# A change to a kernel

A Trainium2 kernel in raw Bass. Each change is traced through the code before it is run; then its result is given, and at the end why.

## The inputs

From the reference program:

~~~python
D_MODEL = 1024
BATCH = 1
SEQ = 256
DEPTH = 1
HEAD_DIM = 64
N_HEADS_MOBA = 8
N_HEADS_FOX = 8
MOBA_WIDTH = N_HEADS_MOBA * HEAD_DIM
FOX_WIDTH = N_HEADS_FOX * HEAD_DIM
MIX_WIDTH = MOBA_WIDTH + FOX_WIDTH
IN_WIDTH = 3 * MOBA_WIDTH + 3 * FOX_WIDTH + N_HEADS_FOX
MOBA_BLOCK = 256
MOBA_TOPK = 3
MOBA_QCHUNK = 64
FOX_QBLOCK = 128
N_BUCKETS = 32
MAX_DISTANCE = 128
N_MEM = 256
XATTN_HEADS = 4
XATTN_HEAD_DIM = D_MODEL // XATTN_HEADS
PEER_HEADS = 8
PEER_NKEYS = 128
PEER_N_EXPERTS = PEER_NKEYS * PEER_NKEYS
PEER_TOPK = 16
PEER_DKEY = 128
PEER_TOKEN_CHUNK = 128
EPS = 1e-6
NEG_INF = -1e30
kernel_name = "hymba_moba_fox_peer_layer"
_drawn_inputs = setup_inputs
def setup_inputs(seed: int = 0) -> dict:
    key = jax.random.key(seed)
    ks = jax.random.split(key, 24)
    nrm = lambda k, shape, s: jax.random.normal(k, shape, jnp.float32) * s
    gain = lambda k, shape: 1.0 + 0.01 * jax.random.normal(k, shape, jnp.float32)
    L = DEPTH
    return {
        "x": nrm(ks[0], (BATCH, SEQ, D_MODEL), 1.0),
        "mem": nrm(ks[1], (BATCH, N_MEM, D_MODEL), 1.0),
        "norm_mix": gain(ks[2], (L, D_MODEL)),
        "w_in": nrm(ks[3], (L, D_MODEL, IN_WIDTH), D_MODEL ** -0.5),
        "b_forget": 2.0 + 0.1 * jax.random.normal(ks[4], (L, N_HEADS_FOX), jnp.float32),
        "rel_bias": nrm(ks[5], (N_BUCKETS, N_HEADS_MOBA), 0.5),
        "g_moba_out": gain(ks[6], (L, MOBA_WIDTH)),
        "g_fox_out": gain(ks[7], (L, FOX_WIDTH)),
        "w_out": nrm(ks[8], (L, MIX_WIDTH, D_MODEL), MIX_WIDTH ** -0.5),
        "norm_xattn": gain(ks[9], (L, D_MODEL)),
        "norm_mem": gain(ks[10], (L, D_MODEL)),
        "w_xq": nrm(ks[11], (L, D_MODEL, D_MODEL), D_MODEL ** -0.5),
        "w_xk": nrm(ks[12], (L, D_MODEL, D_MODEL), D_MODEL ** -0.5),
        "w_xv": nrm(ks[13], (L, D_MODEL, D_MODEL), D_MODEL ** -0.5),
        "w_xo": nrm(ks[14], (L, D_MODEL, D_MODEL), D_MODEL ** -0.5),
        "norm_ffn": gain(ks[15], (L, D_MODEL)),
        "w_peer_query": nrm(ks[16], (L, D_MODEL, PEER_HEADS * PEER_DKEY), D_MODEL ** -0.5),
        "peer_subkeys_1": nrm(ks[17], (L, PEER_HEADS, PEER_NKEYS, PEER_DKEY // 2), (PEER_DKEY // 2) ** -0.5),
        "peer_subkeys_2": nrm(ks[18], (L, PEER_HEADS, PEER_NKEYS, PEER_DKEY // 2), (PEER_DKEY // 2) ** -0.5),
        "peer_expert_down": nrm(ks[19], (L, PEER_N_EXPERTS, D_MODEL), D_MODEL ** -0.5),
        "peer_expert_up": nrm(ks[20], (L, PEER_N_EXPERTS, D_MODEL), PEER_HEADS ** -0.5),
        "norm_final": gain(ks[21], (D_MODEL,)),
    }
def setup_inputs(seed=0):
    import zlib
    import numpy as np
    out = dict(_drawn_inputs(seed))
    spreads = {}
    factors = {'norm_mix': 3.129,
     'g_moba_out': 5.164,
     'g_fox_out': 5.415,
     'norm_xattn': 8.0,
     'norm_mem': 8.0,
     'norm_ffn': 35.944,
     'norm_final': 30.019}
    for name, (base, spread) in spreads.items():
        noise = np.random.default_rng([zlib.crc32(name.encode()), seed]).standard_normal(out[name].shape)
        drawn = base * np.exp(spread * noise) if base else spread * noise
        out[name] = __import__('jax').numpy.asarray(drawn.astype(out[name].dtype))
    for name, factor in factors.items():
        out[name] = (out[name] * factor).astype(out[name].dtype)
    return out
~~~

## The kernel

This version passes the check below. Parts that the changes do not touch are left out, as marked.

~~~python
import math
from contextlib import ExitStack
import numpy as np
import concourse.bass as bass
from concourse import mybir
P = 128
D = 1024
SEQ = 256
T = SEQ // P
M = 256
KC = D // P
HD = 64
NH = 8
BLK = 512
XH_N, XHD = 4, 256
PH, PK = 8, 16
NKEY = 128
N_BUCKETS, MAX_DISTANCE = 32, 128
EPS = 1e-6
NEG = -1e30
W_SLOTS = 6
MEM_SLOT = 5
HC = BLK // 2
NS = 6
NB = 2
RINGS = ((0, 6), (48, 8), (80, 10), (100, 12))
RING = RINGS[-1][1]
SIDE_END = 148
LAG = 4
SPT = PH * PK
FDIST = 384
# ... lines 32 to 45 left out
def hybrid_layer(nc, A, out, bias_scratch):
    f32, i32, u32, f32r = mybir.dt.float32, mybir.dt.int32, mybir.dt.uint32, mybir.dt.float32r
    ALU, ACT, AX = mybir.AluOpType, mybir.ActivationFunctionType, mybir.AxisListType
    expert_rows = A["expert_rows"]
    blocks = []
    for name, cols in (("w_in", 6), ("w_xk", 2), ("w_xv", 2), ("w_out", 2), ("w_xq", 2), ("w_xo", 2)):
        blocks += [(name, b) for b in range(cols)]
    SLOT = dict(zip(blocks, (0, 1, 2, 3, 4, 0, 1, 2, 3, 4, 0, 1, 2, 3, 4, MEM_SLOT)))
    NTH = {key: [k for k in blocks if SLOT[k] == SLOT[key]].index(key) + 1 for key in blocks}
    BEFORE = {key: [k for k in blocks if SLOT[k] == SLOT[key]][NTH[key] - 2] for key in blocks if NTH[key] > 1}
    halves = [(name, b, i) for name, b in blocks if name in ("w_xk", "w_xv", "w_in") for i in range(2)]
    HN = {key: q for q, key in enumerate(halves)}
    def half_job(q):
        name, b, i = halves[q]
        return {"w_xk": ("mK", b, i), "w_xv": ("mV", b, i), "w_in": ("winv" if i == 0 else "wina", b, i)}[name]
    def HN_of(st):
        return HN[({"mK": "w_xk", "mV": "w_xv"}[st[0]], st[1], st[2])]
    def quarters(name, t, i):
        return [(name, t, i, part) for part in range(4)]
    def high(q):
        return [("high", q, 0)] if q < len(halves) else []
    def low(q):
        return [("low", q, 0)] if q < len(halves) else []
    def head(t, h):
        return ([("PT", t, h)], [("S", t, h + 2)] if h + 2 < 2 * NH else [], [("O", t, h - 1)] if h else [])
    def whole_head(t, h):
        return sum(head(t, h), [])
    W_HALVES = 12
# ... lines 74 to 99 left out
    wout, xq = [quarters("wout", 0, b) for b in range(2)], [quarters("xq", 0, b) for b in range(2)]
    last = quarters(*half_job(len(halves) - 1))
# ... lines 102 to 105 left out
    for part in range(4):
# ... lines 107 to 117 left out
             ("pT", 0, 1), ("start", 0, 0), ("wq_first", 0, 0), ("sc_first", 0, 0), ("sc_first", 0, 1),
             ("y_start", 0, 1), ("root_p", 0, 0), ("top", 0, 0)]
    main += rest[1] + rest[0]
    slots = [((0, 0, 1, 2), ("wq", 0, 0)), (3, ("sc", 0, 0)), (3, ("sc", 0, 1)), ((11, 14, 16, 18), ("wq", 0, 1)), (12, ("root_x", 1, 0)),
             (13, ("xT", 1, 0)), (13, ("xT", 1, 1)), (16, ("rstd_x", 1, 0)), (23, ("sc", 0, 2)), (24, ("sc", 0, 3)),
             ((28, 31, 33, 36), ("xq", 1, 0)), ((38, 41, 43, 46), ("xq", 1, 1))]
    for h in range(XH_N):
# ... lines 125 to 128 left out
              (97, ("root_p", 1, 0)), (100, ("rstd_p", 1, 0)), ((101, 103, 105, 107), ("wq", 1, 0)),
              (111, ("sc", 1, 0)), (112, ("sc", 1, 1)), ((130, 132, 135, 137), ("wq", 1, 1)),
              (141, ("sc", 1, 2)), (142, ("sc", 1, 3))]
    HURRIED = (("wq", 0, 0), ("sc", 0, 0), ("sc", 0, 1))
    OWN = ("root_x", "rstd_x", "xnorm", "square_p", "root_p", "rstd_p")
    def after_slot(n, products):
        own = []
        for i, (at, st) in enumerate(slots):
            if products and isinstance(at, tuple):
                own += [(i, st + (part,)) for part, when in enumerate(at) if when == n]
            elif products:
                own += [(i, st + (None,))] if at == n else []
            else:
                last = at[-1] if isinstance(at, tuple) else at
                own += [(i, st)] if (last if st[0] in OWN else last + (1 if st in HURRIED else LAG)) == n else []
        own.sort(key=lambda e: (e[1][0] in ("xPT",), e[0]))
        return [st for _, st in own]
    def buffer(n):
        since, size = [r for r in RINGS if r[0] <= n][-1]
        return (n - since) % size
    def users(n):
        return [m for m in range(n) if buffer(m) == buffer(n)]
    FREED_BY = {2: ("wout", 1, 1), 4: ("wout", 1, 0), 6: ("xq", 1, 1), 8: ("xO", 1, XH_N - 1), 10: ("xo", 1, 1)}
    def block_heads(t, b):
        return range(1 if t == 0 and b == 0 else 4 * b, 4 * b + 4)
    TOP = ("keys", "key places", "keys out", "more keys", "more key places", "candidates", "sums", "sum places",
           "sums out", "more sums", "more sum places", "pairs", "ones", "picks", "experts", "gates")
    CHOICE = ("pairs", "ones", "picks", "experts")
    FIRST_TOP = TOP[:8] + tuple("first " + part for part in CHOICE) + TOP[8:11] + tuple(
        "last " + part for part in CHOICE) + TOP[15:]
    top_at = {}
    for H in range(1, T * PH):
        for j, part in enumerate(TOP):
            if H in (1, PH):
                n = (5 if H == 1 else SPT - 11) + j // 2
            elif H in (2, 4, PH + 1, PH + 2):
                n = {2: 13, 4: 41, PH + 1: SPT - 3, PH + 2: SPT + 9}[H] + 3 * j // 4
            else:
                n = (H - 1) * PK - (7 if H < 4 else 10) + j
            top_at.setdefault(n, []).append((part, H))
    def whole(steps, part):
        return [st[:3] for st in steps if len(st) == 3 or st[3] in (None, part)]
# ... lines 171 to 174 left out
    v_jobs = [st for st in ordered if st not in m_jobs and
              st[0] in ("gains", "memT", "hT", "forget", "skT", "winv", "S", "oT", "wout", "xT", "xO", "xo")]
    a_jobs = [st for st in ordered if st not in m_jobs and
              st[0] in ("bias", "wina", "PT", "xS", "xPT", "xq", "pT", "wq", "sc", "wq_first", "sc_first")]
    MN = {key: n for n, key in enumerate(m_jobs)}
    VN = {key: n for n, key in enumerate(v_jobs)}
    AN = {key: n for n, key in enumerate(a_jobs)}
    ctx = ExitStack()
    with ctx:
        def sb(name, shape, dt=f32):
            return ctx.enter_context(nc.sbuf_tensor(name, shape, dt))
        def pb(name, shape, dt=f32):
            return ctx.enter_context(nc.psum_tensor(name, shape, dt))
        def sem(name):
            return ctx.enter_context(nc.semaphore(name))
        first = ExitStack()
        with first:
            W_r, SPARE_r, QKVB_r, XH_r, SG_r, diag_r = [
                first.enter_context(nc.sbuf_tensor(name + "_r", shape, f32r))
                for name, shape in (("weights", [P, W_SLOTS, KC * BLK]), ("spare", [P, 4, D]), ("qkvb", [P, 8, D]),
                                    ("x_and_h", [P, T, 2, D]), ("scaled_gffn", [P, 2, D]), ("diag", [P, NS, P]))]
        W = sb("weights", [P, W_SLOTS, KC * BLK])
        SPARE = sb("spare", [P, 4, D])
        QKVB = sb("qkvb", [P, 8, D])
        XH = sb("x_and_h", [P, T, 2, D])
        SG = sb("scaled_gffn", [P, 2, D])
        diag = sb("diag", [P, NS, P])
        Q = QKVB[:, 0:2, :].rearrange("p t (c x) -> p t c x", c=KC)
        K = QKVB[:, 2:4, :].rearrange("p t (c x) -> p t c x", c=KC)
        V = QKVB[:, 4:6, :]
        B = QKVB[:, 6:8, :].rearrange("p a (h x) -> p (a h) x", h=4)
        X = [XH[:, t, 0, :] for t in range(T)]
        HTpage = [XH[:, t, 1, :] for t in range(T)]
        HT = [h.rearrange("p (c x) -> p c x", c=KC) for h in HTpage]
        KM = sb("mem_k", [P, KC, M])
        VM = sb("mem_v", [P, 2, D])
        XS = SG[:, 0, :]
        XQ = XS[:, :].rearrange("p (c x) -> p c x", c=KC)
        gffn = SG[:, 1, :]
        ident = sb("ident", [P, P])
        FM = sb("fox_mask", [P, SEQ])
        Ssb = sb("s_sb", [P, 2, SEQ])
        both = sb("probs_and_t", [P, 4, SEQ])
        Pr, PT = both[:, 0:2, :], both[:, 2:4, :]
        XPr = sb("x_probs", [P, 2, M])
        XPT = sb("x_probs_t", [P, 2, M])
        skT = sb("subkeys_t", [P, PH, NKEY])
# ... lines 222 to 238 left out
        kv = sb("key_vals", [P, 2, PK])
        ku = sb("key_idx", [P, 2, PK], u32)
        kf = sb("key_idx_f", [P, 2, PK])
        tv = sb("top_vals", [P, PK])
        pos = sb("top_pos", [P, PK], u32)
        pab = sb("pos_ab", [P, 2, PK], u32)
        pabf = sb("pos_ab_f", [P, 2, PK])
        hot = sb("one_hot", [P, 2, PK, PK])
        iota16 = sb("iota16", [P, PK])
        picked = sb("picked", [P, 2, PK])
        tneg = sb("top_neg", [P, 1])
        texp = sb("top_exp", [P, PK])
        tsum = sb("top_sum", [P, 1])
        tinv = sb("top_inv", [P, 1])
        IDX = sb("expert_idx", [P, 3, PK], i32)
        GATE = sb("gates", [P, 3, PK])
# ... lines 255 to 259 left out
        cand = Ssb[:, 0, :]
        sc = Ssb[:, 1, :].rearrange("p (a x) -> p a x", a=2)
        ROWS = [QKVB[:, 2 * i:2 * i + 2, :].rearrange("p a x -> p (a x)") for i in range(NB)]
# ... lines 263 to 266 left out
        def wslot(name, b):
            return SLOT[(name, b)]
        def wblk(name, b):
            return W[:, wslot(name, b), :].rearrange("p (k c) -> p k c", k=KC)
        SALL = [XH[:, 0, :, :].rearrange("p a x -> p (a x)"), W[:, wslot("w_xq", 1), 0:2 * D]]
        QR = [XS[:, :].rearrange("p (h x) -> p h x", h=PH),
# ... lines 273 to 277 left out
        YS = X
# ... lines 279 to 285 left out
        def half_block(q, of):
            wname, b, half = halves[q]
            return of[:, wslot(wname, b), :].rearrange("p (k c) -> p k c", k=KC)[:, :, half * HC:(half + 1) * HC]
# ... lines 289 to 294 left out
        YP = [y, v_pair]
        HP = [hp, a_pair]
        v_full, v_free = sem("v_full"), sem("v_free")
        a_full, a_free = sem("a_full"), sem("a_free")
# ... lines 299 to 318 left out
        top_in, top_exp, idx_ready, gate_ready = sem("top_in"), sem("top_e"), sem("idx_ready"), sem("gate_ready")
# ... lines 320 to 323 left out
        w_done, hp_ready, top_ch = sem("w_done"), sem("hp_ready"), sem("top_ch")
        out_ready, out_done = sem("out_ready"), sem("out_done")
        def bank_of(key):
            if key in MN:
                return mb[MN[key] % 2]
            return vb[VN[key] % 2] if key in VN else ab[AN[key] % 2]
        def full(key):
            if key in MN:
                return m_full, MN[key] + 1
            return (v_full, VN[key] + 1) if key in VN else (a_full, AN[key] + 1)
        def freed(key):
            if key in MN:
                by_vector = key[0] == "wout"
                return (m_added if by_vector else m_free,
                        len([k for k in m_jobs[:MN[key] + 1] if (k[0] == "wout") == by_vector]))
            return (v_free, VN[key] + 1) if key in VN else (a_free, AN[key] + 1)
        roots = [st for st in ordered if st[0] in ("root_m", "root_h", "o_root", "root_x", "root_p")]
        roots += [("root_y", 0, 0), ("root_y", 1, 0)]
        BY_STEPS = [st for st in roots if st[1] == 1 and st[0] in ("root_x", "root_p")] + [("root_y", 0, 0)]
        SUMS = {key: n + 1 for n, key in enumerate(roots)}
        SQ = {key: n + 1 for n, key in enumerate(st for st in roots if st not in BY_STEPS)}
        scales = [st for st in whole(main, 3) + [st for _, st in slots]
                  if st[0] in ("scale_m", "scale_h", "o_scale")]
        XN = {key: n + 1 for n, key in enumerate(scales)}
        SN = {key[1:]: n for n, key in enumerate(st for st in main if st[0] == "S")}
        def col(name, t, i):
            return {"root_m": i, "root_h": 2 + t, "o_root": 4 + 2 * t + i, "root_x": 8 + 2 * t,
                    "root_p": 9 + 2 * t, "root_y": 12 + t}[name]
# ... lines 352 to 354 left out
        def rms(name, t):
            return stat[:, col(name, t, 0):col(name, t, 0) + 1]
        MEM = [MEMS[:, 0, m, :] for m in range(2)]
        MEMT = [MEMS[:, 1, m, :].rearrange("p (c x) -> p c x", c=KC) for m in range(2)]
        block = ctx.enter_context(nc.Block())
        def load_gain(engine, r):
            name, lo, n = (("norm_mix", 0, 8), ("g_moba_out", 8, 4), ("g_fox_out", 12, 4), ("norm_xattn", 16, 8),
                           ("norm_mem", 24, 8), ("norm_ffn", 32, 8))[r]
            engine.dma_start(grow[lo:lo + n, :], A[name][0].rearrange("(k p) -> k p", p=P)).then_inc(ld_gain, 16)
        @block.sync
        def _(sp):
            def used_up(name, b):
                if name == "w_out":
                    return full(("wout", 1, b))
                return full(({"w_xk": "mK", "w_xv": "mV", "w_in": "wina"}[name], b, 1))
            def load_block(name, b):
                key = (name, b)
                if key in BEFORE:
                    sp.wait_ge(*used_up(*BEFORE[key]))
                src = A[name][0].rearrange("(k p) c -> p k c", p=P)[:, :, b * BLK:(b + 1) * BLK]
                sp.dma_start(W[:, SLOT[key], :].rearrange("p (k c) -> p k c", k=KC), src)\
                    .then_inc(w_full[SLOT[key]], 16)
# ... lines 377 to 432 left out
            def link(ins, n):
                ins.then_inc(pool_ch, 1)
                pool.wait_ge(pool_ch, n)
# ... lines 436 to 459 left out
        def _(act):
# ... lines 461 to 465 left out
            def square(key, src, junk):
                norm_n[0] += 1
                n = col(*key)
                nc.scalar.activation(junk, src, ACT.Square, scale=D ** -0.5 if key in BY_STEPS else 1.0,
                                     accum_out=stat[:, n:n + 1]).then_inc(sum_done, 1)
            def root(key, src, junk, width):
                square(key, src, junk)
                root_of_sum(key, width)
            def root_of_sum(key, width):
                n = col(*key)
                if key in BY_STEPS:
                    return
                act.wait_ge(sum_done, norm_n[0])
                nc.scalar.activation(stat[:, n:n + 1], stat[:, n:n + 1], ACT.Sqrt, bias=eps[:, 0:1],
                                     scale=1.0 / width).then_inc(sq_done, 1)
            def job(key):
                act.wait_ge(*full(key))
                return bank_of(key)
            def step(name, t, i):
# ... lines 485 to 567 left out
                elif name == "xS":
# ... lines 569 to 571 left out
                    nc.scalar.activation(XPr[:, n % 2, :], src[:, 0:M], ACT.Exp, bias=xnmx[:, n % 2:n % 2 + 1],
                                         scale=rms("root_x", t),
                                         accum_out=xsum[:, n % 2:n % 2 + 1]).then_inc(a_free, 1)
                elif name == "xPT":
                    src = job(key)
                    act.copy(XPT[:, i % 2, :], src[:, 0:M]).then_inc(a_free, 1)
                elif name == "square_p":
                    act.wait_ge(v_free, VN[("xo", t, 1)] + 1)
                    square(("root_p", t, 0), X[t], XS[:, :])
                elif name == "root_p":
                    root_of_sum(key, D)
                elif name in ("wq", "wq_first"):
                    src = job(key)
                    if name == "wq_first":
                        act.wait_ge(sum_done, norm_n[0])
                    hs = block_heads(t, i) if name == "wq" else range(1)
                    lo, hi = hs[0], hs[-1] + 1
                    act.copy(QR[t][:, lo:hi, :], src[:, (lo - 4 * i) * P:(hi - 4 * i) * P]
                             .rearrange("p (c x) -> p c x", x=P)).then_inc(freed(key)[0], 1)
                elif name in ("sc", "sc_first"):
                    src = job(key)
                    if t == 0:
                        act.wait_ge(hp_ready, 1)
                    dst = SALL[t].rearrange("p (h s x) -> p h s x", s=2, x=NKEY)
                    b = i // 2
                    hs = block_heads(t, b) if name == "sc" else range(1)
                    lo, hi = hs[0], hs[-1] + 1
                    act.copy(dst[:, lo:hi, i % 2, :], src[:, (lo - 4 * b) * NKEY:(hi - 4 * b) * NKEY]
                             .rearrange("p (h x) -> p h x", x=NKEY)).then_inc(freed(key)[0], 1)
            def top_softmax(H):
                act.wait_ge(top_in, H + 1)
                nc.scalar.activation(texp[:], tv[:], ACT.Exp, bias=tneg[:, 0:1], scale=rms("root_p", H // PH),
                                     accum_out=tsum[:, 0:1])\
                    .then_inc(top_exp, 1)
            def weight(n):
                i, H, k = n % NS, n // PK, n % PK
# ... lines 608 to 636 left out
        def _(dve):
            chain = [0]
            def link(ins):
                ins.then_inc(dve_ch, 1)
                chain[0] += 1
                dve.wait_ge(dve_ch, chain[0])
            def job(key):
                dve.wait_ge(*full(key))
                return bank_of(key)
            def rstd(key):
                c = col(*key)
                if key in BY_STEPS:
                    return rsqrt_by_steps(key, stat[:, c:c + 1])
                dve.wait_ge(sq_done, SQ[key])
                link(nc.vector.reciprocal(stat[:, c:c + 1], stat[:, c:c + 1]))
                return stat[:, c:c + 1]
# ... lines 653 to 667 left out
            def gained(key, half, dst, c0):
                src = job(key)
                gain = gcol[:, c0 + 4 * half:c0 + 4 * half + 4].unsqueeze(2).broadcast_to([P, 4, P])
                nc.vector.tensor_tensor(dst[:, 4 * half:4 * half + 4, :],
                                        src[:, :].rearrange("p (c x) -> p c x", c=4),
                                        gain, ALU.mult).then_inc(freed(key)[0], 1)
            def step(name, t, i):
                key = (name, t, i)
                if name == "top":
                    dve.wait_ge(io_ready, 1)
                    dve.wait_ge(a_free, AN[("sc_first", 0, 1)] + 1)
                    for part in FIRST_TOP:
                        if part == "sums out":
                            rstd(("root_p", 0, 0))
                        top_part(part, 0)
                if name == "gains":
                    src = job(key)
                    nc.vector.tensor_copy(gcol[:, :], src[:, 0:40]).then_inc(v_free, 1)
                    dve.wait_ge(v_free, VN[key] + 1)
                elif name == "scale_m":
                    r = rstd(("root_m", 0, i))
                    nc.vector.tensor_scalar(MEM[i], MEM[i], r, None, ALU.mult).then_inc(xs_done, 1)
                elif name == "scale_h":
                    r = rstd(("root_h", t, 0))
# ... lines 692 to 796 left out
                    nc.vector.tensor_scalar(m, m, rms("root_x", t), None, ALU.mult).then_inc(xmax, 1)
# ... lines 798 to 809 left out
                elif name == "start":
                    dve.wait_ge(*freed(("xq", 0, 1)))
                    dve.wait_ge(ld_gffn, 16)
                    nc.vector.tensor_tensor(HP[0][:, :], X[0], gffn[:, :], ALU.mult).then_inc(hp_ready, 1)
            top_n = [0]
            def t_mark(ins):
                ins.then_inc(top_ch, 1)
                top_n[0] += 1
                return top_n[0]
            def after(k):
                dve.wait_ge(top_ch, k)
            top_mark = {}
            def top_part(part, H):
                H3, scores = H % 3, static_scores(H)
                lo = 8 if part.startswith("more") else 0
                ks = slice(0, PK)
                if part.startswith(("first", "last")):
                    ks = slice(0, 8) if part.startswith("first") else slice(8, PK)
                    part = part.split()[1]
                nk = ks.stop - ks.start
                side = [sc[:, s, :] if lo else scores[:, s * NKEY:(s + 1) * NKEY] for s in range(2)]
                if part in ("keys", "more keys"):
                    if lo == 0:
# ... lines 833 to 858 left out
                elif part in ("sum places", "more sum places"):
# ... lines 860 to 862 left out
                    if lo:
                        nc.vector.tensor_scalar(tneg[:, 0:1], tv[:, 0:1], -1.0, rms("root_p", H // PH),
                                                ALU.mult, ALU.mult).then_inc(top_in, 1)
                elif part == "sums out":
                    after(top_mark["sum places"])
                    top_mark[part] = t_mark(nc.vector.match_replace(cand[:, :], tv[:, 0:8], cand[:, :], -3e38))
                elif part == "pairs":
                    after(top_mark["sum places"])
                    t_mark(nc.vector.tensor_scalar(pab[:, 0, ks], pos[:, ks], 4, None, ALU.logical_shift_right))
                    after(t_mark(nc.vector.tensor_scalar(pab[:, 1, ks], pos[:, ks], 15, None, ALU.bitwise_and)))
                    top_mark[part] = t_mark(nc.vector.tensor_copy(pabf[:, :, ks], pab[:, :, ks]))
                elif part == "ones":
                    after(top_mark["pairs"])
                    for s in range(2):
                        top_mark[part] = t_mark(nc.vector.tensor_tensor(
                            hot[:, s, ks, :], pabf[:, s, ks].unsqueeze(2).broadcast_to([P, nk, PK]),
                            iota16[:, :].unsqueeze(1).broadcast_to([P, nk, PK]), ALU.is_equal))
                elif part == "picks":
                    after(top_mark["ones"])
                    for s in range(2):
                        top_mark[part] = t_mark(nc.vector.tensor_tensor(
                            hot[:, s, ks, :], hot[:, s, ks, :],
                            kf[:, s, :].unsqueeze(1).broadcast_to([P, nk, PK]), ALU.mult))
                elif part == "experts":
                    after(top_mark["picks"])
                    after(t_mark(nc.vector.tensor_reduce(picked[:, :, ks], hot[:, :, ks, :], AX.X, ALU.add)))
                    nc.vector.scalar_tensor_tensor(out=IDX[:, H3, ks], in0=picked[:, 0, ks], scalar=float(NKEY),
                                                   in1=picked[:, 1, ks], op0=ALU.mult, op1=ALU.add)\
                        .then_inc(idx_ready, 1)
                elif part == "gates":
                    dve.wait_ge(top_exp, H + 1)
                    after(t_mark(nc.vector.reciprocal(tinv[:, :], tsum[:, :])))
                    nc.vector.tensor_scalar(GATE[:, H3, :], texp[:, :], tinv[:, 0:1], None, ALU.mult)\
                        .then_inc(gate_ready, 1)
                    dve.sem_clear(top_ch)
            def static_scores(H):
                return SALL[H // PH][:, (H % PH) * 2 * NKEY:(H % PH + 1) * 2 * NKEY]
            def dot(n):
                i, rows = n % NS, ROWS[buffer(n)][:, 0:D]
                dve.wait_ge(row_in[buffer(n)], 16 * (len(users(n)) + 1))
                if n >= NS:
                    dve.wait_ge(gelu_done, n - NS + 1)
                nc.vector.tensor_tensor_reduce(out=rows, in0=HP[n // SPT][:, :], in1=rows,
                                               scale=1.0, scalar=0.0, op0=ALU.mult, op1=ALU.add,
                                               accum_out=dots[:, i:i + 1]).then_inc(dot_done, 1)
            def start_second():
                dve.wait_ge(a_free, len(a_jobs))
                nc.vector.tensor_tensor(HP[1][:, :], X[1], gffn[:, :], ALU.mult).then_inc(hp_ready, 1)
            def finish(t, rows):
                r = rstd(("root_y", t, 0))
                dve.wait_ge(ld_gfin, 16)
                nc.vector.scalar_tensor_tensor(out=YS[t], in0=rows, scalar=r, in1=gfin,
                                               op0=ALU.mult, op1=ALU.mult).then_inc(out_ready, 1)
            for st in whole(main, 3):
                step(*st)
            scores_from = {1: ("sc", 0, 1), 4: ("sc", 0, 3), PH: ("sc", 1, 1), PH + 4: ("sc", 1, 3)}
            for n in range(T * SPT):
                if n == SPT:
                    start_second()
                if n % SPT == 0:
                    dve.wait_ge(hp_ready, n // SPT + 1)
                dot(n)
                if n < SIDE_END:
                    for st in after_slot(n, False):
                        step(*st)
                for part, H in top_at.get(n, []):
                    if part == "keys" and H in scores_from:
                        dve.wait_ge(*freed(scores_from[H]))
                    top_part(part, H)
                if n == SPT + NS:
# ... lines 933 to 936 left out
        def _(pe):
            def bank_for(key):
                before = MN if key in MN else VN if key in VN else AN
                jobs = m_jobs if key in MN else v_jobs if key in VN else a_jobs
                if before[key] >= 2:
                    pe.wait_ge(*freed(jobs[before[key] - 2]))
                return bank_of(key)
            def weights(name, b):
                pe.wait_ge(w_full[SLOT[(name, b)]], 16 * NTH[(name, b)])
                return wblk(name, b)
            def transposes(key, rows, half):
                bank = bank_for(key)
                for c in range(4):
                    k = 4 * half + c
                    ins = nc.tensor.transpose(bank[:, c * P:(c + 1) * P], rows[:, k * P:(k + 1) * P], ident[:, :])
                ins.then_inc(full(key)[0], 1)
            def product(bank, lo, n, lhs, rhs, chunks=KC, some=None):
                for k in some or range(chunks):
                    ins = nc.tensor.matmul(bank[:, lo:lo + n], lhs(k), rhs(k), start=(k == 0), stop=(k == chunks - 1))
                return ins
            def split_product(bank, lo, n, a_high, a_low, b_high, b_low, some=range(KC), first=False):
                for k in some:
                    if first and k % 4 == 0:
                        pe.wait_ge(first_low, k // 4 + 1)
                        pe.wait_ge(hl_ready, T * (k // 4 + 1))
                    for p, (a, b) in enumerate(((a_high, b_high), (a_high, b_low), (a_low, b_high))):
                        ins = nc.tensor.matmul(bank[:, lo:lo + n], a(k), b(k),
                                               start=(k == 0 and p == 0), stop=(k == KC - 1 and p == 2))
                return ins
            def h_high(k):
                return HH_r[:, :, k * P:(k + 1) * P]
            def h_low(k):
                return HL_r[:, :, k * P:(k + 1) * P]
            def mem_high(k):
                return MH_r[:, :, k * P:(k + 1) * P]
            def mem_low(k):
                return ML_r[:, :, k * P:(k + 1) * P]
# ... lines 974 to 986 left out
            def quarter(part):
                return range(4) if part is None else range(part, part + 1)
            def step(name, t, i, part=None):
# ... lines 990 to 1123 left out
                elif name == "pT":
                    pe.wait_ge(*freed(("xo", t, i)))
                    transposes(key, X[t], i)
                elif name == "y_start":
                    pe.wait_ge(*freed(("xo", t, i)))
                    pe.wait_ge(o_raw, 2 * T)
                    y_start(t, i)
                elif name in ("wq", "wq_first"):
                    w, bank = w_query[i], bank_of(key)
                    if begins:
                        pe.wait_ge(ld_query[i], 16)
                        pe.wait_ge(*freed(("pT", t, 0 if name == "wq_first" else 1)))
                        if key == late_query[0]:
                            pe.wait_ge(dot_done, SPT)
                        bank_for(key)
                    if name == "wq_first":
                        product(bank, 0, P, lambda k: w[:, k, 0:P], lambda k: HT[t][:, k, :], some=range(4))
                        pe.wait_ge(*freed(("pT", t, 1)))
                        ins = product(bank, 0, P, lambda k: w[:, k, 0:P], lambda k: HT[t][:, k, :], some=range(4, KC))
                    for c in quarter(part) if name == "wq" else []:
                        if 4 * i + c in block_heads(t, i):
                            ins = product(bank, c * P, P, lambda k: w[:, k, c * P:(c + 1) * P],
                                          lambda k: HT[t][:, k, :])
                    if ends:
                        ins.then_inc(full(key)[0], 1)
                elif name in ("sc", "sc_first"):
                    quad, lo = i // 2, (i % 2) * HD
                    pe.wait_ge(*freed(("wq" if name == "sc" else "wq_first", t, quad)))
                    bank = bank_for(key)
                    for h in block_heads(t, quad) if name == "sc" else range(1):
                        hh = h - 4 * quad
                        ins = nc.tensor.matmul(bank[:, hh * NKEY:(hh + 1) * NKEY], QR[t][lo:lo + HD, h, :],
                                               skT[lo:lo + HD, h, :], start=True, stop=True)
                    ins.then_inc(full(key)[0], 1)
            def y_start(t, b):
                nc.tensor.matmul(YP[t][:, b * BLK:(b + 1) * BLK], ident[:, :], X[t][:, b * BLK:(b + 1) * BLK],
                                 start=True, stop=False)
            def up(n, i, r, t, last):
                pe.wait_ge(diag_done, n + 1)
                for b in range(2):
                    ins = nc.tensor.matmul(YP[t][:, b * BLK:(b + 1) * BLK], diag[:, i, :],
                                           ROWS[r][:, D + b * BLK:D + (b + 1) * BLK], start=False, stop=last)
                ins.then_inc(up_used, 1)
            def flat_up(n):
                up(n, n % NS, buffer(n), n // SPT, n % SPT == SPT - 1)
            def warm(products):
                for _ in range(products):
                    nc.tensor.matmul(y[:, 0:P], ident[:, :], ident[:, :], start=True, stop=True)
# ... lines 1172 to 1195 left out
INPUTS = ["x", "mem", "norm_mix", "w_in", "b_forget", "rel_bias", "g_moba_out", "g_fox_out", "w_out", "norm_xattn",
          "norm_mem", "w_xq", "w_xk", "w_xv", "w_xo", "norm_ffn", "w_peer_query", "peer_subkeys_1",
          "peer_subkeys_2", "peer_expert_down", "peer_expert_up", "norm_final"]
def kernel(**inputs):
# ... lines 1200 to 1208 left out
    for key, a in arrays.items():
        aps[key[3:]] = nc.dram_tensor(key, a.shape, mybir.dt.from_np(a.dtype), kind="ExternalInput").ap()
    out = nc.dram_tensor("out", (1, SEQ, D), mybir.dt.float32, kind="ExternalOutput").ap()
    bias_scratch = nc.dram_tensor("bias_scratch", (NH, P, FDIST), mybir.dt.float32).ap()
# ... lines 1213 to 1216 left out
~~~

## The check

Each version is built for the chip and then run in the instruction-level simulator with its race detector on. The run must end, and the outputs must be finite and agree with the reference within bounds. A version can fail by a data race, a semaphore race, a deadlock, NaN or inf, wrong values, a read of memory that it has not written, or a refusal by the build. The simulator fills memory that was never written with NaN and refuses most reads of bytes that still belong to an earlier tile.

## Change 1, to the kernel above

~~~diff
--- before.py
+++ after.py
@@ -118,7 +118,8 @@
              ("pT", 0, 1), ("start", 0, 0), ("wq_first", 0, 0), ("sc_first", 0, 0), ("sc_first", 0, 1),
              ("y_start", 0, 1), ("root_p", 0, 0), ("top", 0, 0)]
     main += rest[1] + rest[0]
-    slots = [((0, 0, 1, 2), ("wq", 0, 0)), (3, ("sc", 0, 0)), (3, ("sc", 0, 1)), ((11, 14, 16, 18), ("wq", 0, 1)), (12, ("root_x", 1, 0)),
+    slots = [(0, ("wq_next", 0, 0)), (1, ("sc_next", 0, 0)), (1, ("sc_next", 0, 1)), ((4, 4, 4, 7), ("wq", 0, 0)),
+             (9, ("sc", 0, 0)), (9, ("sc", 0, 1)), ((11, 14, 16, 18), ("wq", 0, 1)), (12, ("root_x", 1, 0)),
              (13, ("xT", 1, 0)), (13, ("xT", 1, 1)), (16, ("rstd_x", 1, 0)), (23, ("sc", 0, 2)), (24, ("sc", 0, 3)),
              ((28, 31, 33, 36), ("xq", 1, 0)), ((38, 41, 43, 46), ("xq", 1, 1))]
     for h in range(XH_N):
@@ -129,7 +130,7 @@
               (97, ("root_p", 1, 0)), (100, ("rstd_p", 1, 0)), ((101, 103, 105, 107), ("wq", 1, 0)),
               (111, ("sc", 1, 0)), (112, ("sc", 1, 1)), ((130, 132, 135, 137), ("wq", 1, 1)),
               (141, ("sc", 1, 2)), (142, ("sc", 1, 3))]
-    HURRIED = (("wq", 0, 0), ("sc", 0, 0), ("sc", 0, 1))
+    HURRIED = (("wq_next", 0, 0), ("sc_next", 0, 0), ("sc_next", 0, 1), ("wq", 0, 0), ("sc", 0, 0), ("sc", 0, 1))
     OWN = ("root_x", "rstd_x", "xnorm", "square_p", "root_p", "rstd_p")
     def after_slot(n, products):
         own = []
@@ -149,18 +150,19 @@
     def users(n):
         return [m for m in range(n) if buffer(m) == buffer(n)]
     FREED_BY = {2: ("wout", 1, 1), 4: ("wout", 1, 0), 6: ("xq", 1, 1), 8: ("xO", 1, XH_N - 1), 10: ("xo", 1, 1)}
-    def block_heads(t, b):
-        return range(1 if t == 0 and b == 0 else 4 * b, 4 * b + 4)
+    def block_heads(name, t, b):
+        if name.endswith("_first"):
+            return range(1)
+        if name.endswith("_next"):
+            return range(1, 2)
+        return range(2 if t == 0 and b == 0 else 4 * b, 4 * b + 4)
     TOP = ("keys", "key places", "keys out", "more keys", "more key places", "candidates", "sums", "sum places",
            "sums out", "more sums", "more sum places", "pairs", "ones", "picks", "experts", "gates")
-    CHOICE = ("pairs", "ones", "picks", "experts")
-    FIRST_TOP = TOP[:8] + tuple("first " + part for part in CHOICE) + TOP[8:11] + tuple(
-        "last " + part for part in CHOICE) + TOP[15:]
     top_at = {}
     for H in range(1, T * PH):
         for j, part in enumerate(TOP):
             if H in (1, PH):
-                n = (5 if H == 1 else SPT - 11) + j // 2
+                n = (4 if H == 1 else SPT - 11) + j // 2
             elif H in (2, 4, PH + 1, PH + 2):
                 n = {2: 13, 4: 41, PH + 1: SPT - 3, PH + 2: SPT + 9}[H] + 3 * j // 4
             else:
@@ -175,7 +177,8 @@
     v_jobs = [st for st in ordered if st not in m_jobs and
               st[0] in ("gains", "memT", "hT", "forget", "skT", "winv", "S", "oT", "wout", "xT", "xO", "xo")]
     a_jobs = [st for st in ordered if st not in m_jobs and
-              st[0] in ("bias", "wina", "PT", "xS", "xPT", "xq", "pT", "wq", "sc", "wq_first", "sc_first")]
+              st[0] in ("bias", "wina", "PT", "xS", "xPT", "xq", "pT", "wq", "sc", "wq_first", "sc_first",
+                                                                "wq_next", "sc_next")]
     MN = {key: n for n, key in enumerate(m_jobs)}
     VN = {key: n for n, key in enumerate(v_jobs)}
     AN = {key: n for n, key in enumerate(a_jobs)}
@@ -580,21 +583,25 @@
                     square(("root_p", t, 0), X[t], XS[:, :])
                 elif name == "root_p":
                     root_of_sum(key, D)
-                elif name in ("wq", "wq_first"):
+                elif name in ("wq", "wq_first", "wq_next"):
                     src = job(key)
                     if name == "wq_first":
                         act.wait_ge(sum_done, norm_n[0])
-                    hs = block_heads(t, i) if name == "wq" else range(1)
+                    hs = block_heads(name, t, i)
                     lo, hi = hs[0], hs[-1] + 1
                     act.copy(QR[t][:, lo:hi, :], src[:, (lo - 4 * i) * P:(hi - 4 * i) * P]
                              .rearrange("p (c x) -> p c x", x=P)).then_inc(freed(key)[0], 1)
-                elif name in ("sc", "sc_first"):
+                elif name == "sc_next":
+                    src = job(key)
+                    act.wait_ge(hp_ready, 1)
+                    act.copy(SALL[0][:, (2 + i) * NKEY:(3 + i) * NKEY], src[:, 0:NKEY]).then_inc(a_free, 1)
+                elif name == "sc":
                     src = job(key)
                     if t == 0:
                         act.wait_ge(hp_ready, 1)
                     dst = SALL[t].rearrange("p (h s x) -> p h s x", s=2, x=NKEY)
                     b = i // 2
-                    hs = block_heads(t, b) if name == "sc" else range(1)
+                    hs = block_heads(name, t, b)
                     lo, hi = hs[0], hs[-1] + 1
                     act.copy(dst[:, lo:hi, i % 2, :], src[:, (lo - 4 * b) * NKEY:(hi - 4 * b) * NKEY]
                              .rearrange("p (h x) -> p h x", x=NKEY)).then_inc(freed(key)[0], 1)
@@ -675,11 +682,7 @@
                 key = (name, t, i)
                 if name == "top":
                     dve.wait_ge(io_ready, 1)
-                    dve.wait_ge(a_free, AN[("sc_first", 0, 1)] + 1)
-                    for part in FIRST_TOP:
-                        if part == "sums out":
-                            rstd(("root_p", 0, 0))
-                        top_part(part, 0)
+                    first_head([job(("sc_first", 0, s))[:, 0:NKEY] for s in range(2)])
                 if name == "gains":
                     src = job(key)
                     nc.vector.tensor_copy(gcol[:, :], src[:, 0:40]).then_inc(v_free, 1)
@@ -819,14 +822,80 @@
             def after(k):
                 dve.wait_ge(top_ch, k)
             top_mark = {}
+            def first_head(side):
+                blocks = cand[:, :].rearrange("p (i j a b) -> p i j a b", i=2, j=2, a=8)
+                low, high = slice(0, 8), slice(8, PK)
+                def experts(ks, nk, nb):
+                    for s in range(2):
+                        m = t_mark(nc.vector.tensor_tensor(
+                            hot[:, s, ks, 0:nb], pabf[:, s, ks].unsqueeze(2).broadcast_to([P, nk, nb]),
+                            iota16[:, 0:nb].unsqueeze(1).broadcast_to([P, nk, nb]), ALU.is_equal))
+                    after(m)
+                    for s in range(2):
+                        m = t_mark(nc.vector.tensor_tensor(
+                            hot[:, s, ks, 0:nb], hot[:, s, ks, 0:nb],
+                            kf[:, s, 0:nb].unsqueeze(1).broadcast_to([P, nk, nb]), ALU.mult))
+                    after(m)
+                    after(t_mark(nc.vector.tensor_reduce(picked[:, :, ks], hot[:, :, ks, 0:nb], AX.X, ALU.add)))
+                    nc.vector.scalar_tensor_tensor(out=IDX[:, 0, ks], in0=picked[:, 0, ks], scalar=float(NKEY),
+                                                   in1=picked[:, 1, ks], op0=ALU.mult, op1=ALU.add)\
+                        .then_inc(idx_ready, 1)
+                for s in range(2):
+                    m = t_mark(nc.vector.max(kv[:, s, low], side[s]))
+                after(m)
+                for s in range(2):
+                    places = t_mark(nc.vector.max_index(ku[:, s, low], kv[:, s, low], side[s]))
+                sums = t_mark(nc.vector.tensor_tensor(blocks[:, 0, 0], kv[:, 0, low].unsqueeze(2).broadcast_to([P, 8, 8]),
+                                                      kv[:, 1, low].unsqueeze(1).broadcast_to([P, 8, 8]), ALU.add))
+                after(sums)
+                after(t_mark(nc.vector.max(tv[:, low], cand[:, 0:64])))
+                after(t_mark(nc.vector.max_index(pos[:, low], tv[:, low], cand[:, 0:64])))
+                t_mark(nc.vector.tensor_scalar(pab[:, 0, low], pos[:, low], 3, None, ALU.logical_shift_right))
+                m = t_mark(nc.vector.tensor_scalar(pab[:, 1, low], pos[:, low], 7, None, ALU.bitwise_and))
+                t_mark(nc.vector.tensor_copy(kf[:, :, low], ku[:, :, low]))
+                after(m)
+                after(t_mark(nc.vector.tensor_copy(pabf[:, :, low], pab[:, :, low])))
+                experts(low, 8, 8)
+                for s in range(2):
+                    nc.vector.match_replace(sc[:, s, :], kv[:, s, low], side[s], -3e38).then_inc(a_free, 1)
+                    dve.wait_ge(*freed(("sc_first", 0, s)))
+                nc.vector.tensor_scalar(tneg[:, 0:1], tv[:, 0:1], -1.0, rstd(("root_p", 0, 0)),
+                                        ALU.mult, ALU.mult).then_inc(top_in, 1)
+                for s in range(2):
+                    m = t_mark(nc.vector.max(kv[:, s, high], sc[:, s, :]))
+                after(m)
+                for s in range(2):
+                    places = t_mark(nc.vector.max_index(ku[:, s, high], kv[:, s, high], sc[:, s, :]))
+                t_mark(nc.vector.tensor_tensor(blocks[:, 0, 1], kv[:, 0, low].unsqueeze(2).broadcast_to([P, 8, 8]),
+                                               kv[:, 1, high].unsqueeze(1).broadcast_to([P, 8, 8]), ALU.add))
+                for j, of in enumerate((low, high)):
+                    m = t_mark(nc.vector.tensor_tensor(
+                        blocks[:, 1, j], kv[:, 0, high].unsqueeze(2).broadcast_to([P, 8, 8]),
+                        kv[:, 1, of].unsqueeze(1).broadcast_to([P, 8, 8]), ALU.add))
+                after(m)
+                after(t_mark(nc.vector.match_replace(cand[:, :], tv[:, low], cand[:, :], -3e38)))
+                after(t_mark(nc.vector.max(tv[:, high], cand[:, :])))
+                after(t_mark(nc.vector.max_index(pos[:, high], tv[:, high], cand[:, :])))
+                of_pos = pab[:, :, :].rearrange("p s (h x) -> p (s h) x", h=2)
+                as_f = picked[:, :, :].rearrange("p s (h x) -> p (s h) x", h=2)
+                for r, (by, mask) in enumerate(((4, 8), (3, 8), (3, 7))):
+                    t_mark(nc.vector.tensor_scalar(of_pos[:, r, :], pos[:, high], by, mask, ALU.logical_shift_right,
+                                                   ALU.bitwise_and))
+                m = t_mark(nc.vector.tensor_scalar(of_pos[:, 3, :], pos[:, high], 7, None, ALU.bitwise_and))
+                t_mark(nc.vector.tensor_copy(kf[:, :, high], ku[:, :, high]))
+                after(m)
+                after(t_mark(nc.vector.tensor_copy(as_f, of_pos)))
+                after(t_mark(nc.vector.tensor_tensor(pabf[:, :, high], as_f[:, 0:2, :], as_f[:, 2:4, :], ALU.add)))
+                experts(high, 8, PK)
+                dve.wait_ge(top_exp, 1)
+                after(t_mark(nc.vector.reciprocal(tinv[:, :], tsum[:, :])))
+                nc.vector.tensor_scalar(GATE[:, 0, :], texp[:, :], tinv[:, 0:1], None, ALU.mult)\
+                    .then_inc(gate_ready, 1)
+                dve.sem_clear(top_ch)
+                top_n[0] = 0
             def top_part(part, H):
                 H3, scores = H % 3, static_scores(H)
                 lo = 8 if part.startswith("more") else 0
-                ks = slice(0, PK)
-                if part.startswith(("first", "last")):
-                    ks = slice(0, 8) if part.startswith("first") else slice(8, PK)
-                    part = part.split()[1]
-                nk = ks.stop - ks.start
                 side = [sc[:, s, :] if lo else scores[:, s * NKEY:(s + 1) * NKEY] for s in range(2)]
                 if part in ("keys", "more keys"):
                     if lo == 0:
@@ -868,26 +937,26 @@
                     top_mark[part] = t_mark(nc.vector.match_replace(cand[:, :], tv[:, 0:8], cand[:, :], -3e38))
                 elif part == "pairs":
                     after(top_mark["sum places"])
-                    t_mark(nc.vector.tensor_scalar(pab[:, 0, ks], pos[:, ks], 4, None, ALU.logical_shift_right))
-                    after(t_mark(nc.vector.tensor_scalar(pab[:, 1, ks], pos[:, ks], 15, None, ALU.bitwise_and)))
-                    top_mark[part] = t_mark(nc.vector.tensor_copy(pabf[:, :, ks], pab[:, :, ks]))
+                    t_mark(nc.vector.tensor_scalar(pab[:, 0, :], pos[:, :], 4, None, ALU.logical_shift_right))
+                    after(t_mark(nc.vector.tensor_scalar(pab[:, 1, :], pos[:, :], 15, None, ALU.bitwise_and)))
+                    top_mark[part] = t_mark(nc.vector.tensor_copy(pabf[:, :, :], pab[:, :, :]))
                 elif part == "ones":
                     after(top_mark["pairs"])
                     for s in range(2):
                         top_mark[part] = t_mark(nc.vector.tensor_tensor(
-                            hot[:, s, ks, :], pabf[:, s, ks].unsqueeze(2).broadcast_to([P, nk, PK]),
-                            iota16[:, :].unsqueeze(1).broadcast_to([P, nk, PK]), ALU.is_equal))
+                            hot[:, s, :, :], pabf[:, s, :].unsqueeze(2).broadcast_to([P, PK, PK]),
+                            iota16[:, :].unsqueeze(1).broadcast_to([P, PK, PK]), ALU.is_equal))
                 elif part == "picks":
                     after(top_mark["ones"])
                     for s in range(2):
                         top_mark[part] = t_mark(nc.vector.tensor_tensor(
-                            hot[:, s, ks, :], hot[:, s, ks, :],
-                            kf[:, s, :].unsqueeze(1).broadcast_to([P, nk, PK]), ALU.mult))
+                            hot[:, s, :, :], hot[:, s, :, :],
+                            kf[:, s, :].unsqueeze(1).broadcast_to([P, PK, PK]), ALU.mult))
                 elif part == "experts":
                     after(top_mark["picks"])
-                    after(t_mark(nc.vector.tensor_reduce(picked[:, :, ks], hot[:, :, ks, :], AX.X, ALU.add)))
-                    nc.vector.scalar_tensor_tensor(out=IDX[:, H3, ks], in0=picked[:, 0, ks], scalar=float(NKEY),
-                                                   in1=picked[:, 1, ks], op0=ALU.mult, op1=ALU.add)\
+                    after(t_mark(nc.vector.tensor_reduce(picked[:, :, :], hot[:, :, :, :], AX.X, ALU.add)))
+                    nc.vector.scalar_tensor_tensor(out=IDX[:, H3, :], in0=picked[:, 0, :], scalar=float(NKEY),
+                                                   in1=picked[:, 1, :], op0=ALU.mult, op1=ALU.add)\
                         .then_inc(idx_ready, 1)
                 elif part == "gates":
                     dve.wait_ge(top_exp, H + 1)
@@ -913,15 +982,19 @@
                 dve.wait_ge(ld_gfin, 16)
                 nc.vector.scalar_tensor_tensor(out=YS[t], in0=rows, scalar=r, in1=gfin,
                                                op0=ALU.mult, op1=ALU.mult).then_inc(out_ready, 1)
+            after_dots = ("wout", 1, 0)
             for st in whole(main, 3):
-                step(*st)
-            scores_from = {1: ("sc", 0, 1), 4: ("sc", 0, 3), PH: ("sc", 1, 1), PH + 4: ("sc", 1, 3)}
+                if st != after_dots:
+                    step(*st)
+            scores_from = {1: ("sc_next", 0, 1), 2: ("sc", 0, 1), 4: ("sc", 0, 3), PH: ("sc", 1, 1), PH + 4: ("sc", 1, 3)}
             for n in range(T * SPT):
                 if n == SPT:
                     start_second()
                 if n % SPT == 0:
                     dve.wait_ge(hp_ready, n // SPT + 1)
                 dot(n)
+                if n == 1:
+                    step(*after_dots)
                 if n < SIDE_END:
                     for st in after_slot(n, False):
                         step(*st)
@@ -1128,29 +1201,36 @@
                     pe.wait_ge(*freed(("xo", t, i)))
                     pe.wait_ge(o_raw, 2 * T)
                     y_start(t, i)
-                elif name in ("wq", "wq_first"):
+                elif name in ("wq", "wq_first", "wq_next"):
                     w, bank = w_query[i], bank_of(key)
                     if begins:
                         pe.wait_ge(ld_query[i], 16)
                         pe.wait_ge(*freed(("pT", t, 0 if name == "wq_first" else 1)))
                         if key == late_query[0]:
                             pe.wait_ge(dot_done, SPT)
+                        if name == "wq_next":
+                            pe.wait_ge(*freed(("sc_first", 0, 1)))
                         bank_for(key)
                     if name == "wq_first":
                         product(bank, 0, P, lambda k: w[:, k, 0:P], lambda k: HT[t][:, k, :], some=range(4))
                         pe.wait_ge(*freed(("pT", t, 1)))
                         ins = product(bank, 0, P, lambda k: w[:, k, 0:P], lambda k: HT[t][:, k, :], some=range(4, KC))
-                    for c in quarter(part) if name == "wq" else []:
-                        if 4 * i + c in block_heads(t, i):
+                    for c in quarter(part) if name != "wq_first" else []:
+                        if 4 * i + c in block_heads(name, t, i):
                             ins = product(bank, c * P, P, lambda k: w[:, k, c * P:(c + 1) * P],
                                           lambda k: HT[t][:, k, :])
                     if ends:
                         ins.then_inc(full(key)[0], 1)
-                elif name in ("sc", "sc_first"):
+                elif name in ("sc_first", "sc_next"):
+                    pe.wait_ge(*freed((name.replace("sc", "wq"), 0, 0)))
+                    bank, h, lo = bank_for(key), block_heads(name, 0, 0)[0], i * HD
+                    nc.tensor.matmul(bank[:, 0:NKEY], QR[0][lo:lo + HD, h, :], skT[lo:lo + HD, h, :],
+                                     start=True, stop=True).then_inc(full(key)[0], 1)
+                elif name == "sc":
                     quad, lo = i // 2, (i % 2) * HD
-                    pe.wait_ge(*freed(("wq" if name == "sc" else "wq_first", t, quad)))
+                    pe.wait_ge(*freed(("wq", t, quad)))
                     bank = bank_for(key)
-                    for h in block_heads(t, quad) if name == "sc" else range(1):
+                    for h in block_heads(name, t, quad):
                         hh = h - 4 * quad
                         ins = nc.tensor.matmul(bank[:, hh * NKEY:(hh + 1) * NKEY], QR[t][lo:lo + HD, h, :],
                                                skT[lo:lo + HD, h, :], start=True, stop=True)
~~~

### Trace

1. The hunks, in order.
 - `slots`: adds `wq_next` (0) and `sc_next` (1, 1), and moves `("wq",0,0)` to 4,4,4,7 and `("sc",0,0)` and `("sc",0,1)` to 9.
 - `HURRIED`: gains the new names.
 - `block_heads`: takes a name and returns head 0, head 1, heads 2..3, or whole blocks.
 - `CHOICE`/`FIRST_TOP` removed; head 1's top starts at n=4.
 - `a_jobs`: three more entries, touching AN, `a_full`, `a_free` and `ab`.
 - ACT: `sc_first` copy removed; `sc_next` copies into `SALL[0]`.
 - DVE `top`: calls `first_head` on two PSUM banks.
 - `first_head`: touches `kv, ku, kf, cand, sc, tv, pos, pab, pabf, hot, picked, IDX, tneg, GATE`, with `top_ch, idx_ready, a_free, top_in, top_exp, gate_ready`.
 - `top_part`: loses `ks`/`nk`.
 - DVE loop: `("wout",1,0)` moves behind dot 1; `scores_from` gains entries.
 - PE: handles `wq_next`, `sc_next` and `sc_first`.

2. Slots and heads. `wq_next` computes c=1 into bank columns 128:256. ACT copies `src[:, (1-0)*P:(2-0)*P]` to `QR[0][:,1:2]`, which agrees. `("wq",0,0)` has heads 2..3: parts 0 and 1 issue nothing, and parts 2 and 3 fill columns 256:512. ACT reads 256:512. `ins` is set in part 3, where the job should end; the line defining `ends` is left out. This closes.

3. Do the new slots deadlock? ACT takes HURRIED steps one slot after the last product: `wq_next` at 1, `sc_next` at 2, `wq` at 8, `sc` at 10. PE's `sc_next` at 1 waits for ACT's slot 1, the same relation as the former `sc` at 3 with ACT at 3. DVE's "keys" for H=1 at n=4 waits for ACT's slot 2, where the old pair was 5 and 4. H=2 at 13 waits for ACT's slot 10. `("wq",0,0)` at slot 4 needs the bank of `("sc_next",0,0)`, freed at 2. PE's `wq(0,1)` at 11 needs `sc(0,0)`, freed at 10. No cycle shows in the printed lines.

4. `a_free` has two incrementing engines. DVE does `match_replace(...).then_inc(a_free, 1)` and then `dve.wait_ge(*freed(("sc_first", 0, s)))`. Could ACT's `wq_next` increment stand in for one of these? PE has `if name == "wq_next": pe.wait_ge(*freed(("sc_first", 0, 1)))` before the product, so ACT's job wait cannot pass until both DVE increments landed. Earlier ACT increments are behind `freed(("wq_first",0,0))`, which PE waits for before `sc_first`. The total stays one per a job, so `start_second`'s `len(a_jobs)` holds. The three extra jobs flip bank parity, but `bank_of` and `freed` follow AN on every engine.

5. PSUM reads in `first_head`. Both `a_full` waits are issued by the list of `job` calls before the first `max`. PE does not write either bank again before `wq_next`, which waits. Each instruction has one PSUM tensor input, and everything starts at partition 0. The Trainium skill's PSUM page forbids two engines on one bank and quadrant at once; the waits keep them apart.

6. `SALL[0]` overlays X[0] and HT[0]. `sc_next` writes columns 256:512 of X[0]. HP[0]'s read is behind `act.wait_ge(hp_ready, 1)`. PE's `y_start` reads are issued before `sc_next`'s matmul, and the tensor engine page says matmuls start and complete in program order, so ACT's `a_full` wait covers them. Head 0's scores no longer go there, and no `top_part` call uses H=0.

7. `first_head`, low half. `blocks[:,0,0]` is columns 0..63, index 8a+b. The eight largest pair sums need (a+1)(b+1) ≤ 8, so they lie in this 8x8. `>>3` and `&7` recover a and b. `kf[:, :, low]` is marked before `pabf`'s awaited mark, so it is complete before `experts` multiplies by it. `IDX[:,0,low]` increments `idx_ready` once, and the high half once more, as the former two "experts" parts did.

8. High half. The four blocks give index 128i+64j+8a+b. `(pos>>4)&8` = 8i, `(pos>>3)&8` = 8j, `(pos>>3)&7` = a, `pos&7` = b. The sum of rows 0:2 and 2:4 gives the two ranks. The reuse of `picked` as `as_f` follows the low `scalar_tensor_tensor` by many awaited DVE operations on the strict FIFO queue. Values are right here.

9. The softmax handshake. `first_head` issues `nc.vector.tensor_scalar(tneg[:, 0:1], tv[:, 0:1], -1.0, rstd(...))...then_inc(top_in, 1)` directly after the two `match_replace` calls. At that point only `tv[:, low]` has been written, by `nc.vector.max(tv[:, low], cand[:, 0:64])`. What does ACT read on `top_in`? `top_softmax(0)` does `act.wait_ge(top_in, 0 + 1)` and then `nc.scalar.activation(texp[:], tv[:], ACT.Exp, bias=tneg[:, 0:1], ..., accum_out=tsum[:, 0:1])`: all sixteen columns.

10. Who writes `tv[:, 8:16]`, and when? `after(t_mark(nc.vector.max(tv[:, high], cand[:, :])))`, which comes after two `max`, two `max_index`, three sums and a `match_replace`, all issued after `top_in` rose to 1. That write increments only `top_ch`, which the printed ACT lines never wait on. In the old order, `top_in` was incremented in "more sum places", behind "more sums". The diff leaves `top_softmax` unchanged.

11. Could a later wait on ACT save it? The caller of `top_softmax` is among lines left out. No printed wait links ACT to the high `max`. DVE's own `dve.wait_ge(top_exp, 1)` comes after `experts(high, ...)`, so it orders ACT before the gates, not ACT after or before the write to `tv[:, high]`. Hence ACT's read of `tv[:, 8:16]` and DVE's write of them are unordered. ACT is very likely first, since DVE has eight operations still to finish; it would then read columns that this kernel has not written, making `texp`, `tsum` and all head 0 gates NaN. The access pair remains a race on either timing.

12. The moved `wout`. `whole(main, 3)` yields `("wout",1,0)`, skipped and issued after dot 1. Rows 0 and 1 use QKVB; `FREED_BY` first names `("wout",1,0)` for row 4, and DVE performs it before dot 2. Vector job order is kept, and `xT(1,*)` comes at 13. No cycle shows; the inner `step` lines are left out.

13. `sem_clear(top_ch)` follows the awaited reciprocal, the last mark, and `top_n[0] = 0` matches it. Closed.

14. Weighing. Bank, `a_free` and index changes close. The early `top_in` does not: ACT reads all of `tv` with nothing ordering it against DVE's write of the upper eight columns. The race detector should name this pair. NaN in `texp` from the unwritten half is the alternative face of the same fault. The forecast is a data race on `tv`.

Verdict before the run: it fails with a data race (chance of passing: 5 in 100).

### Result

The version read memory that it had not written, or went out of bounds.

~~~text
RuntimeError: Attempt to read data for sbuf tensor top_vals (id: 48) accessed memory that's partially uninitialized
~~~

## Trying a fix

Steps 9 to 11 found it: `top_vals` (id 48) is `tv`, and the "partially uninitialized" part is its upper eight columns, the alternative named in step 14. A repair must raise `top_in` only after the awaited high `max`; moving its instruction there leaves `top_softmax` intact.

~~~diff
--- before.py
+++ after.py
@@ -860,6 +860,4 @@
                     nc.vector.match_replace(sc[:, s, :], kv[:, s, low], side[s], -3e38).then_inc(a_free, 1)
                     dve.wait_ge(*freed(("sc_first", 0, s)))
-                nc.vector.tensor_scalar(tneg[:, 0:1], tv[:, 0:1], -1.0, rstd(("root_p", 0, 0)),
-                                        ALU.mult, ALU.mult).then_inc(top_in, 1)
                 for s in range(2):
                     m = t_mark(nc.vector.max(kv[:, s, high], sc[:, s, :]))
@@ -876,4 +874,6 @@
                 after(t_mark(nc.vector.match_replace(cand[:, :], tv[:, low], cand[:, :], -3e38)))
                 after(t_mark(nc.vector.max(tv[:, high], cand[:, :])))
+                nc.vector.tensor_scalar(tneg[:, 0:1], tv[:, 0:1], -1.0, rstd(("root_p", 0, 0)),
+                                        ALU.mult, ALU.mult).then_inc(top_in, 1)
                 after(t_mark(nc.vector.max_index(pos[:, high], tv[:, high], cand[:, :])))
                 of_pos = pab[:, :, :].rearrange("p s (h x) -> p (s h) x", h=2)
~~~

The vector engine waits for the high `max` before it issues the instruction that raises `top_in`, so the activation finds all sixteen columns of `tv` written. The count of `top_in` is unchanged, and `top_exp` is still awaited later, so no cycle arises in the printed lines. The move takes `rstd` along, before any dot. The remaining risk is a second fault in the new slots or the moved `wout`, whose inner lines are left out. Chance of passing: 80 in 100.

The patched version passed the check.

The pass bears out the early increment as the fault; the patched version was not run on a chip. The patch cures it: `top_in` now rises after the awaited high `max`. It gives up only the early start of head 0's exponential, which one activation over all of `tv` cannot have. "A repair must raise `top_in` only after" that `max` is too strong: a further semaphore for the activation would also serve. Moving `rstd` was not tested alone.

## Why change 1 failed

The rule comes from the code: a semaphore vouches only for writes completed before its increment, and the Trainium skill's overview says engines run in parallel and synchronize only through semaphores. Before the change, `FIRST_TOP` put "more sum places", which raised `top_in`, after "more sums". A chip would be harmed too: ACT could take stale columns into `texp` and `tsum`, spoiling head 0's gates (not run).

The trace in hindsight. Steps 9 and 10 found the real lines, and the count of eight operations before the high `max` is right. The error is in what steps 11 and 14 expected the check to report.

Step 11's "The access pair remains a race on either timing" is true of the order, since nothing orders the read against the write. Step 14 concluded that "The race detector should name this pair" and forecast a data race, without asking which check meets the fault first. Step 10 shows that nothing in this head has written the upper columns when `top_in` rises, and step 11 itself calls ACT "very likely first". With the read first, there is no earlier write to conflict with, only unwritten bytes.

The check lists a read of memory not written as its own failure. Steps 11 and 14 did consider the unwritten half, but expected it as NaN in `texp`; the run stopped at the read itself. The trace named no second fault, and the patched version showed none.

To carry over. When a change raises a semaphore earlier, as between the halves of a split computation, compare the consumer's full operand with what is written at that point. If the missing part has never been written and the consumer runs first, expect an uninitialized read before a reported race.
